# A change to a kernel

A Trainium2 kernel in raw Bass. Each change is traced through the code before it is run; then its result is given, and at the end why.

## The inputs

From the reference program:

~~~python
D_MODEL = 1024
BATCH = 1
SEQ = 256
DEPTH = 2
CTX_LEN = 256
GRID_W = 64
RET_HEADS = 4
RET_DK = 128
RET_DV = 128
RET_W = RET_HEADS * RET_DV
RET_CHUNK = 128
NA_HEADS = 8
NA_DH = 64
NA_W = NA_HEADS * NA_DH
NA_WIN_ROWS = 8
NA_WIN_COLS = 16
NA_ROW_BLOCK = 8
GQA_HEADS = 8
GQA_KV_HEADS = 2
GQA_DH = 64
GQA_W = GQA_HEADS * GQA_DH
GQA_KV_W = GQA_KV_HEADS * GQA_DH
Q_BLOCK = 128
ROPE_THETA = 10000.0
EPS = 1e-6
N_BRANCH = 3
IN_SPLITS = (RET_W, RET_W, RET_W, RET_W, NA_W, NA_W, NA_W, NA_W, GQA_W, GQA_KV_W, GQA_KV_W, GQA_W, N_BRANCH * D_MODEL)
IN_COLS = 4 * RET_W + 4 * NA_W + 2 * GQA_W + 2 * GQA_KV_W + N_BRANCH * D_MODEL
N_MIXERS = 2
N_A = (DEPTH + 1) // 2
N_B = DEPTH // 2
D_FF = 2816
LRU_WIDTH = D_MODEL
LRU_HEADS = 16
LRU_HEAD_DIM = LRU_WIDTH // LRU_HEADS
LRU_C = 8.0
CONV_WIDTH = 4
SG_WIDTH = D_MODEL
SG_HEADS = 8
SG_HEAD_DIM = SG_WIDTH // SG_HEADS
CHUNK = 128
NORM_EPS = 1e-6
_drawn_inputs = setup_inputs
def setup_inputs(seed=0):
    out = dict(first_inputs(seed))
    for name, value in second_inputs(seed + 1).items():
        if name != "x":
            out[name + "_2"] = value
    return out
def setup_inputs(seed=0):
    import zlib
    import numpy as np
    out = dict(_drawn_inputs(seed))
    spreads = {}
    factors = {'norm_w': 2.894,
     'ret_gn_w': 5.487,
     'na_rpb': 8.0,
     'q_norm_w': 8.0,
     'k_norm_w': 8.0,
     'rec_gate_a_b_2': 60.81,
     'rec_gate_x_b_2': 32.919,
     'sg_v_norm_2': 3.601}
    for name, (base, spread) in spreads.items():
        noise = np.random.default_rng([zlib.crc32(name.encode()), seed]).standard_normal(out[name].shape)
        drawn = base * np.exp(spread * noise) if base else spread * noise
        out[name] = jnp.asarray(drawn.astype(out[name].dtype))
    for name, factor in factors.items():
        out[name] = (out[name] * factor).astype(out[name].dtype)
    return out
~~~

## The kernel

This version passes the check below. Parts that the changes do not touch are left out, as marked.

~~~python
from contextlib import ExitStack
import numpy as np
import concourse.bass as bass
from concourse import mybir
F32 = mybir.dt.float32
F32R = mybir.dt.float32r
ALU = mybir.AluOpType
ACT = mybir.ActivationFunctionType
AX_X = mybir.AxisListType.X
P = 128
D = 1024
KC = D // P
SEQ = 256
BOTH = 2 * SEQ
DEPTH = 2
GRID_W = 64
# ... lines 17 to 20 left out
DH = 64
# ... lines 22 to 24 left out
EPS = 1e-6
RAW = 6
SPLIT = 3
AHEAD = 2
IN_AT = dict(zip(
    "rq rk rv rg nq nk nv ng gq gk gv gg mg".split(),
    np.cumsum([0, 512, 512, 512, 512, 512, 512, 512, 512, 512, 128, 128, 512]).tolist(),
))
# ... lines 33 to 56 stand in the diff
                out += [("mg", layer, 2 * q), ("mg", layer, 2 * q + 1), ("w_ret_o", layer, q)]
# ... lines 58 to 60 left out
    for layer in range(DEPTH):
# ... lines 62 to 74 left out
NT = len(TILES)
# ... lines 76 to 84 left out
        cols = slice(P * n, P * n + P)
        if kind == "ada":
            out[t] = a["ada_w"][layer][P * which[1]:P * which[1] + P, D * n:D * n + D]
        elif kind in ("gq", "gg"):
            out[t] = column_tile(a["w_in"][layer], IN_AT[kind] + GQA_COLS[n])
        elif kind in IN_AT:
# ... lines 91 to 93 left out
        elif kind in ("w_na_o", "w_ret_o"):
# ... lines 95 to 97 left out
        elif kind in ("ffn_g", "ffn_u"):
# ... lines 99 to 125 left out
def lay_out_params(a):
    rows = {
# ... lines 128 to 136 left out
        "rec_gate_x_b": by_partition(a["rec_gate_x_b_2"].reshape(1, -1)),
# ... lines 138 to 150 stand in the diff
    pos = np.where(((p % DH) < 32)[:, None], (t // GRID_W)[None], (t % GRID_W)[None]).astype(np.float32)
    ang = (pos * freqs[p % 16][:, None]).astype(np.float32)
    sign = np.where(p % 32 < 16, -1.0, 1.0)[:, None]
# ... lines 154 to 162 stand in the diff
    return np.concatenate([rows[n].astype(np.float32) for n, _ in CONSTS], axis=1)
def lay_out_bias(rpb):
    pad = np.pad(rpb, ((0, 0), (0, 0), (0, 0), (GRID_W - 16, GRID_W - 16)))
    shifted = np.stack([pad[..., GRID_W - 1 - q:2 * GRID_W - 1 - q] for q in range(GRID_W)], axis=3)
    by_row = np.stack([shifted[:, :, 5 - r:11 - r] for r in range(2)], axis=2)
# ... lines 168 to 180 stand in the diff
        self.br, self.branch, self.c, self.cols = br, branch, c, cols
        self.dc, self.evac, self.f, self.first_half = dc, evac, f, first_half
        self.g, self.gate, self.h, self.half_n = g, gate, h, half_n
        self.hp, self.j, self.job, self.k = hp, j, job, k
        self.key_at, self.keys, self.layer, self.live = key_at, keys, layer, live
        self.m, self.m_n, self.mixer, self.norm = m, m_n, mixer, norm
        self.o_use, self.outs, self.part, self.s_use = o_use, outs, part, s_use
        self.slot, self.sq, self.src, self.t = slot, sq, src, t
        self.t_use, self.t_uses, self.tile, self.turn = t_use, t_uses, tile, turn
        self.u, self.up, self.what = u, up, what
class Schedule:
    def __init__(self):
        self.steps = []
        self.counts = {}
        self.uses = {}
        self.tile = 0
        self.half = 0
        self.background = []
        self.due = []
        self.section = None
        self.bn = 0
    def count(self, kind):
        n = self.counts.get(kind, 0)
        self.counts[kind] = n + 1
        return n
    def use(self, bank):
        n = self.uses.get(bank, 0)
        self.uses[bank] = n + 1
        return n
    def add(self, kind, **fields):
        step = Step(kind=kind, n=self.count(kind), **fields)
        self.steps.append(step)
        return step
# ... lines 214 to 216 left out
    def fill(self, slots=1):
# ... lines 218 to 223 left out
    def later(self, parts, add_step):
        self.due.append([parts, add_step])
# ... lines 226 to 233 left out
    def product(self, what, src, n, blocks=KC, parts=(3, 3, 2), **fields):
        kind = TILES[self.tile][0]
        assert kind == what, (kind, what, self.tile)
        first_half = blocks < KC and self.half == 0
        job = Step(kind="job", n=self.use("G"), tile=self.tile, src=src, cols=n, blocks=blocks, what=what,
                   first_half=first_half, half_n=self.count("half") if first_half else None, **fields)
        base = 0 if blocks == KC else 4 * self.half
        if base == 0:
            self.split_ahead(self.tile)
        at = 0
# ... lines 244 to 253 left out
def schedule_layer(s, layer, h_norm):
    live = BOTH if layer == 0 else SEQ
    blocks = live // P
    groups = []
    first = {"h": h_norm}
# ... lines 259 to 261 left out
        return s.product(what, n=n, **src())
# ... lines 263 to 265 left out
        job = proj(name, BOTH)
# ... lines 267 to 275 left out
        job = proj(name, live)
# ... lines 277 to 279 left out
        g.slot = g.n % 2
# ... lines 281 to 283 left out
        units = []
# ... lines 285 to 292 left out
        g.units = units
        g.last_unit = units[-1]
        def slot(i):
            def run():
                if i < len(units):
                    u = units[i]
                    u.s_use = s.use("S")
                    s.add("scores", u=u)
                if 0 <= i - 1 < len(units):
                    u = units[i - 1]
                    u.t_use = s.use("T")
                    s.add("turn_probs", u=u)
                if 0 <= i - 2 < len(units):
                    u = units[i - 2]
                    u.o_use = s.use("O")
                    s.add("values", u=u)
            return run
        slots = [slot(i) for i in range(len(units) + 2)]
# ... lines 311 to 315 left out
    def turn_out(g):
        g.out = s.add("turn_out", g=g, m=s.use("M"))
    def retention_units(g):
        def decay():
            g.decay = s.add("decay", g=g)
        def slot(j):
            def run():
                cols = live if j >= 2 else SEQ
                st = s.add("ret_scores", g=g, j=j, cols=cols, s_use=s.use("S"))
                g.last_scores = st
            return run
# ... lines 327 to 333 stand in the diff
        key("nk", g)
        value("nv", g)
        query("nq", g)
        gate("ng", g)
# ... lines 338 to 344 stand in the diff
            ada_tile(s, section, k)
        del ada[:count]
# ... lines 347 to 359 left out
    def merge(branch, q, last_out):
        br = ("na", "ret", "gqa").index(branch)
        mg = []
# ... lines 363 to 368 stand in the diff
            job = s.product(f"w_{branch}_o", n=live, src=f"o_{branch}", blocks=4, norm=None, parts=None,
                            outs=last_out)
            st = s.add("merge", job=job, dc=dc, br=br, gate=mg[i], cols=live,
                       add_n=s.count("add") if br else None, m_n=s.count("m") if br == 2 else None)
            merged["mg"][dc % 2] = st
    na = [g for g in groups if g.branch == "na"]
# ... lines 375 to 379 left out
    def norm_job(name, g, what, n):
# ... lines 381 to 388 stand in the diff
                g.k_rot = rot
            else:
# ... lines 391 to 397 stand in the diff
        norm_job("gq", g, "query", live)
# ... lines 399 to 409 left out
    norm = new_norm(s, live if layer == 0 else SEQ)
    for dc in range(KC):
        job = s.product("w_out", n=live, src="m", norm=None)
# ... lines 413 to 415 left out
        norm.cols = BOTH
    return norm
def ada_tile(s, section, k):
# ... lines 419 to 424 left out
    if k == KC - 1:
# ... lines 426 to 428 left out
        def turn():
            done.m = s.use("M")
# ... lines 431 to 437 stand in the diff
    norm.units.append(st)
# ... lines 439 to 444 left out
    split = norm.how == "ada"
    st = s.add("normed", norm=norm, k=k, f=s.count("f") if split or norm.how == "out" else None,
               h=s.count("h") if split else None, t_use=s.use("T") if norm.how == "out" else None)
    norm.chunks.append(st)
    return st
def build_schedule():
# ... lines 451 to 457 left out
    norm = new_norm(s, BOTH)
# ... lines 459 to 476 stand in the diff
        follow(s, norm, q, [None] * (2 * q) + ups)
    for layer in range(DEPTH):
        norm = schedule_ffn(s, norm, "h", ("mix_norm", layer))
# ... lines 480 to 492 stand in the diff
    ups = []
# ... lines 494 to 499 left out
def schedule_recurrent(s, norm, weight):
# ... lines 501 to 507 stand in the diff
    s.add("rec_gates", c=KC - 1, s_use=s.use("S"))
    for n in range(KC):
        job = s.product("rec_y", n=SEQ, src="h", norm=None)
# ... lines 511 to 526 left out
def schedule_spatial(s, norm, weight):
# ... lines 528 to 530 left out
    def mix(c):
        s.add("sg_mix", c=c, turn=turns[c], s_use=s.use("S"))
    vnorm = new_norm(s, SEQ, "v", ("sg_v_norm", 0))
# ... lines 534 to 547 stand in the diff
# ... lines 548 to 555 left out
    norm = new_norm(s, SEQ, "h", weight)
    ups = []
    for n in range(KC):
        job = s.product(what, n=SEQ, src="mix", norm=None, mixer=mixer)
# ... lines 560 to 567 left out
def block_kernel(nc, weights, params, consts, tokens, rpb, gate_a, gate_x, spatial, spatial_b, out):
# ... lines 569 to 571 left out
    with ctx:
        def sb(name, shape, dt=F32, stack=None):
            return (stack or ctx).enter_context(nc.sbuf_tensor(name, shape, dt))
        def sem(name):
            return ctx.enter_context(nc.semaphore(name))
# ... lines 577 to 586 left out
        ada = sb("ada", [P, DEPTH, 24, 2])
# ... lines 588 to 593 stand in the diff
        lam = sb("lam", [P, 3, KC])
        square = sb("square", [P, 2, BOTH])
# ... lines 596 to 600 left out
        def C_(name):
            at = CONST_AT[name]
            return con[:, at:at + dict(CONSTS)[name]]
# ... lines 604 to 610 left out
        bias = hb("bias", [P, 2, 2, 6 * GRID_W])
# ... lines 612 to 624 left out
        head_rows = k_s
# ... lines 626 to 629 left out
        hb("reserved", [P, 8 * BOTH + 6 * BOTH + 12 * P + BOTH])
        half_tanh, head_sq = scaled[:, 0, :], scaled[:, 1, :]
        merge_tanh = hb("merge_tanh", [P, 2, BOTH])
        ada_rows = merge_tanh[0:4, :, :].rearrange("p a b -> p (a b)")
        work = hb("work", [P, 4, BOTH])
        probs, probs_t = work[:, 0:2, :], work[:, 2:4, :]
        abs_dif = hb("abs_dif", [P, 3 * P])
# ... lines 637 to 640 left out
# ... lines 641 to 646 stand in the diff
# ... lines 647 to 667 left out
        bank = [ctx.enter_context(nc.psum_tensor(f"bank{i}", [P, 512], F32)) for i in range(8)]
        G, S, T, O, M = bank[0:2], bank[2:4], bank[4:6], bank[6], bank[7]
# ... lines 670 to 672 left out
        tile_used = sem("tile_used")
# ... lines 674 to 678 left out
        m_full, m_free = sem("m_full"), sem("m_free")
# ... lines 680 to 686 stand in the diff
# ... lines 687 to 690 left out
# ... lines 691 to 697 stand in the diff
# ... lines 698 to 732 left out
        def rstd_of(norm):
            return scaled[:, 1, 0:SEQ] if norm.how == "v" else rstd[:, 0:norm.cols]
        def g_buf(g, which):
            if which == "q":
                return q_s[:, g.slot, :]
            if g.branch in ("gqa", "gqa_kv"):
                return k_g[:, :] if which == "k" else v_g[:, :, :]
            return k_s[:, g.slot, :] if which == "k" else v_s[:, g.slot, :, :]
# ... lines 741 to 773 left out
        def _(pool):
# ... lines 775 to 799 left out
            def ret_out_step(st):
                nb = st.g.blocks
                pool.wait_ge(bn_step, st.bn_at + 2 * nb + 1)
# ... lines 803 to 809 stand in the diff
# ... lines 810 to 814 left out
            def spatial_weights_step(st):
# ... lines 816 to 821 stand in the diff
                pool.wait_ge(squared, st.n + 1)
                n = st.blocks * st.norm.cols
                if st.add_n:
                    pool.wait_ge(sq_added, st.add_n)
                pool.tensor_tensor(sum_sq[:, 0:n], sum_sq[:, 0:n], square_of(st), ALU.add).then_inc(sq_added, 1)
# ... lines 827 to 833 stand in the diff
# ... lines 834 to 840 left out
            def mixer_parameters(st):
                if st.n % 2:
                    return
                pool.wait_ge(h_lo_ready, st.norm.chunks[KC - 1].h + 1)
                if st.n == 0:
                    pool.memset(gate_w[:, :, :, :], 0.0).then_inc(mix_zero, 1)
                    pool.wait_ge(mix_zero, 1)
                    for i, w in enumerate((gate_a, gate_x)):
                        halves = w.rearrange("(n two) i j -> two i n j", two=2)
                        for j in range(2):
                            at = slice(DH * j, DH * j + DH)
                            pool.dma_start(gate_w[at, i, :, at], halves[j]).then_inc(mix_landed, 16)
                else:
                    pool.dma_start(ws[:, :, :], spatial.rearrange("h p q -> p h q")).then_inc(mix_landed, 16)
                    rows = spatial_b.rearrange("h p -> (h p)").partition_broadcast(P)
                    pool.dma_start(ws_b[:, :, :].rearrange("p h q -> p (h q)"), rows).then_inc(mix_landed, 16)
# ... lines 857 to 860 left out
            def rec_root_step(st):
                pool.wait_ge(root_out, st.n + 1)
# ... lines 863 to 869 stand in the diff
                if st.kind == "scores" and st.u.bias:
# ... lines 871 to 874 left out
        def _(act):
# ... lines 876 to 898 left out
            def ada_rows_step(st):
                u = st.u
                if u.n:
                    act.wait_ge(m_full, last["section"].m + 1)
                last["section"] = u
                for j, use in enumerate(u.t_uses):
                    if j == 0:
                        act.wait_ge(t_full, use + 1)
                    else:
                        act.wait_ge(tile_used, u.tile + 1)
                    nc.scalar.activation(ada_rows[:, 512 * j:512 * j + 512], T[use % 2][0:4, :], ACT.Copy)\
                        .then_inc(t_free[use % 2], 1)
            def split(t, r, t_static=None):
                base = 0 if r is None else r * RAW
                act.wait_ge(raw_landed[t % RAW], 16 * (t // RAW + 1) if r is None else r * 16 + 16 * (t // RAW + 1))
                if t >= SPLIT:
                    act.wait_ge(tile_used, base + (t - SPLIT + 1))
                nc.scalar.activation(w_hi[:, t % SPLIT, :], raw[:, t % RAW, :], ACT.Copy).then_inc(hi_ready, 1)
            def turn_in_step(st):
# ... lines 918 to 920 left out
                nc.scalar.activation(x[:, st.k, :], T[st.t_use % 2][:, :], ACT.Copy).then_inc(t_free[st.t_use % 2], 1)
            def square_step(st):
                act.wait_ge(*residual_ready(st.up, st.k))
                if st.add_n is not None and st.add_n >= 2:
                    act.wait_ge(sq_added, st.add_n - 1)
                c, n = st.norm.cols, st.blocks
# ... lines 927 to 936 stand in the diff
# ... lines 937 to 1013 left out
            def head_evacuate_step(st):
                n = st.cols
                act.wait_ge(*complete(st.job))
                if st.n >= 1:
                    act.wait_ge(rot_done, st.n)
                nc.scalar.activation(head_rows[:, st.n % 2, 0:n], G[st.job.n % 2][:, 0:n], ACT.Copy)\
# ... lines 1020 to 1029 stand in the diff
                    cnt = 0 if r is None else r * 2
                    act.wait_ge(gate_scaled, cnt + (FC * f + i + 1))
                    nc.scalar.activation(silu_g[:, i % 2, :], silu_g[:, i % 2, :], ACT.Silu).then_inc(silu_ready, 1)
                def hid(i, r=None):
                    cnt = 0 if r is None else r * 2
                    act.wait_ge(hid_ready, cnt + (FC * f + i + 1))
                    nc.scalar.activation(hid_hi[:, i % 2, :], hidden[:, i % 2, :], ACT.Copy).then_inc(hid_hi_ready, 1)
                def round_(i, r=None):
# ... lines 1038 to 1041 left out
                    silu(i + 1, r)
# ... lines 1043 to 1049 stand in the diff
                peeled = 2 if t0 + 3 * FC == NT else 0
# ... lines 1051 to 1095 left out
            def sg_turn_step(st):
                act.wait_ge(t_full, st.t_use + 1)
                nc.scalar.activation(sg_vt[:, st.c % 2, :], T[st.t_use % 2][:, 0:SEQ], ACT.Copy)\
# ... lines 1099 to 1109 stand in the diff
            for st in steps:
# ... lines 1111 to 1113 left out
        def _(dve):
# ... lines 1115 to 1140 left out
            def ada_turn_step(st):
# ... lines 1142 to 1146 left out
                dve.tensor_tensor(ada[:, u.layer, KC * u.c:KC * u.c + KC, :],
                                  M[:, 0:2 * KC].rearrange("p (k j) -> p k j", j=2), b, ALU.add).then_inc(m_free, 1)
# ... lines 1149 to 1151 left out
            def ada_scale_step(st):
                at = PARAM_AT["norm_w"] + KC * st.layer
                dve.wait_ge(m_free, ada_m[st.layer])
                for j in range(2):
                    dve.scalar_tensor_tensor(out=ada_a[:, :, j], in0=ada[:, st.layer, KC:2 * KC, j], scalar=1.0,
# ... lines 1157 to 1164 stand in the diff
                dve.wait_ge(h_hi_ready, st.h + 1)
                dve.scalar_tensor_tensor(out=h_lo[:, k, 0:SEQ], in0=x[:, k, 0:SEQ], scalar=norm_weight(st.norm, k),
                                         in1=h_hi[:, k, 0:SEQ].bitcast(F32), op0=ALU.mult, op1=ALU.subtract)\
# ... lines 1168 to 1174 stand in the diff
# ... lines 1175 to 1180 left out
# ... lines 1181 to 1187 stand in the diff
                    if k == 0:
# ... lines 1189 to 1307 left out
            def ret_out_step(st):
# ... lines 1309 to 1316 left out
                dve.tensor_scalar(ret_rs[:, 0:nb], mean_var[:, 0:nb, 1], EPS, None, ALU.add).then_inc(bn_step, 1)
                dve.wait_ge(ret_pow, st.n + 1)
                for b in range(nb):
                    ins = dve.tensor_scalar(out_rows[:, b, :], O[:, P * b:P * b + P],
# ... lines 1321 to 1338 stand in the diff
                dve.wait_ge(m_free, st.m + 1)
                dve.tensor_tensor(dst[:, 0:SEQ], head_rows[:, st.n % 2, 0:SEQ], head_sq[:, 0:SEQ], ALU.add).then_inc(rot_done, 1)
            def ffn_step(st):
# ... lines 1342 to 1370 left out
                    mult(i + 1, r)
# ... lines 1372 to 1378 stand in the diff
                peeled = 2 if t0 + 3 * FC == NT else 0
# ... lines 1380 to 1459 left out
            run = {"split": lambda st: split(st.t), "turn_in": turn_in_step, "ada_turn": ada_turn_step,
                   "ada_scale": ada_scale_step, "rms": rms_step, "normed": normed_step, "value_turn": value_turn_step,
                   "split_x": split_x_step, "rec_y": rec_y_step, "sg_v": sg_v_step, "sg_u": sg_u_step,
# ... lines 1463 to 1469 stand in the diff
                if st.kind in run:
                    run[st.kind](st)
        @block.tensor
        def _(pe):
# ... lines 1474 to 1525 left out
            def ada_turn_step(st):
                u = st.u
                for use in u.t_uses:
                    pe.wait_ge(*t_out(use))
                pe.wait_ge(m_free, u.m)
                for k in range(KC):
                    ins = nc.tensor.matmul(M[:, 2 * k:2 * k + 2], ada_rows[:, P * k:P * k + P], C_("parts")[0:4, :],
                                           start=True, stop=True)
                ins.then_inc(m_full, 1)
            m_waited, mix_waited = [0], [0]
            def m_base(job):
                return 0 if job.tile < TILES.index(("w_out", 1, 0)) else KC
            def turn_in_step(st):
# ... lines 1539 to 1542 left out
                for b in range(4):
# ... lines 1544 to 1557 stand in the diff
                    return
# ... lines 1559 to 1564 left out
            def value_turn_step(st):
                pe.wait_ge(*evacuated(st.evac.job))
                pe.wait_ge(m_free, st.m)
# ... lines 1568 to 1622 left out
            def ret_out_step(st):
                g = st.g
                pe.wait_ge(*s_out(g.last_scores.s_use))
                pe.wait_ge(m_free, g.v_turn.m + 1)
# ... lines 1627 to 1635 left out
# ... lines 1636 to 1645 stand in the diff
            def ffn_step(st):
                f, t0, norm = st.n, st.t, st.norm
                def up(i, which, r=None, first=False):
                    t = t0 + ffn_tile(which, i)
                    base, cnt = (0, 0) if r is None else (r * 6, r * 2)
                    pe.wait_ge(lo_ready, base + (t + 1))
# ... lines 1652 to 1674 left out
                def round_(i, r=None):
                    up(i + 1, "g", r)
# ... lines 1677 to 1684 stand in the diff
                    round_(2, r)
                down(FC - 1, last=True)
            def rec_gates_step(st):
# ... lines 1688 to 1718 left out
            run = {"product": product_step, "ada_tile": ada_tile_step, "ada_turn": ada_turn_step, "turn_in": turn_in_step, "rms": rms_step,
# ... lines 1720 to 1726 stand in the diff
                    run[st.kind](st)
def kernel(**inputs):
# ... lines 1729 to 1744 left out
    args = [nc.dram_tensor(f"in_{n}", v.shape, F32, kind="ExternalInput").ap() for n, v in arrays.items()]
    args.append(nc.dram_tensor("out", (SEQ, D), F32, kind="ExternalOutput").ap())
# ... lines 1747 to 1749 left out
~~~

## The check

Each version is built for the chip and then run in the instruction-level simulator with its race detector on. The run must end, and the outputs must be finite and agree with the reference within bounds. A version can fail by a data race, a semaphore race, a deadlock, NaN or inf, wrong values, a read of memory that it has not written, or a refusal by the build. The simulator fills memory that was never written with NaN and refuses most reads of bytes that still belong to an earlier tile.

## Change 1, to the kernel above

~~~diff
--- before.py
+++ after.py
@@ -33,24 +33,27 @@
 GQA_COLS = [np.r_[DH * c:DH * c + DH, DH * (c + 4):DH * (c + 4) + DH] for c in range(4)]
 ADA_FIRST = [(0, 0), (0, 1)]
 ADA_BESIDE = [(0, 2), (1, 0), (1, 1), (1, 2)]
-ADA_SLOTS = [0] * 4 + [3, 3, 2] * 4
+ADA_SLOTS = [0] * 4 + [1] * 12 + [2] * 10
 def tile_order():
     out = [("ada", layer, section, k) for layer, section in ADA_FIRST for k in range(KC)]
     for layer in range(DEPTH):
         ada = [("ada", *section, k) for section in ADA_BESIDE for k in range(KC)] if layer == 0 else []
-        slots = list(ADA_SLOTS)
+        slots = list(ADA_SLOTS) if layer == 0 else [0] * len(ADA_SLOTS)
+        def beside(tile):
+            count = slots.pop(0)
+            found = [tile] + ada[:count]
+            del ada[:count]
+            return found
         for c in range(4):
             for n, name in enumerate(("nk", "nv", "nq", "ng")):
                 out.append((name, layer, c))
         for h in range(4):
             for n, name in enumerate(("rk", "rv", "rq", "rg")):
-                out.append((name, layer, h))
-                count = slots.pop(0)
-                out += ada[:count]
-                del ada[:count]
+                out += beside((name, layer, h))
         for q in range(4):
-            out += [("mg", layer, KC + 2 * q), ("mg", layer, KC + 2 * q + 1), ("w_na_o", layer, q)]
-        out += [("gk", layer, 0), ("gv", layer, 0)]
+            out += beside(("mg", layer, KC + 2 * q)) + beside(("mg", layer, KC + 2 * q + 1))
+            out.append(("w_na_o", layer, q))
+        out += beside(("gk", layer, 0)) + beside(("gv", layer, 0))
         for c in range(4):
             out += [("gq", layer, c), ("gg", layer, c)]
             for q in {0: [], 1: [0], 2: [1], 3: [2, 3]}[c]:
@@ -138,13 +141,13 @@
         "rec_lambda": by_partition(a["rec_lambda_2"]), "sg_v_norm": by_partition(a["sg_v_norm_2"]),
     }
     return np.ascontiguousarray(np.concatenate([rows[n] for n, _ in PARAMS], axis=1))
-CONSTS = [("ident", P), ("mean_all", P), ("mean_head", P), ("swap", P), ("cos", SEQ), ("sin", SEQ),
-          ("dif", 3 * P), ("window", GRID_W), ("parts", 2)]
+CONSTS = [("ident", P), ("swap", P), ("cos", SEQ), ("sin", SEQ),
+          ("dif", 3 * P), ("window", GRID_W), ("parts", 2), ("ones", 1),
+          ("heads", 2)]
 CONST_AT = dict(zip([n for n, _ in CONSTS], np.cumsum([0] + [w for _, w in CONSTS]).tolist()))
 NCONST = sum(w for _, w in CONSTS)
 def shape_tables():
     p = np.arange(P)
-    head = (p[:, None] // DH == p[None, :] // DH)
     partner = np.where(p % 32 < 16, p + 16, p - 16)
     t = np.arange(SEQ)
     freqs = (np.float32(10000.0) ** (-np.arange(16, dtype=np.float32) / 16)).astype(np.float32)
@@ -154,9 +157,9 @@
     qc, kc = (p % GRID_W)[:, None], np.arange(GRID_W)[None]
     start = np.clip(qc - 8, 0, GRID_W - 16)
     rows = {
-        "ident": np.eye(P), "mean_all": np.full((P, P), 1.0 / D), "mean_head": head / DH,
-        "swap": (p[:, None] == partner[None, :]), "cos": np.cos(ang), "sin": np.sin(ang) * sign,
+        "ident": np.eye(P), "swap": (p[:, None] == partner[None, :]), "cos": np.cos(ang), "sin": np.sin(ang) * sign,
         "dif": np.arange(3 * P)[None] - P - p[:, None],
+        "ones": np.full((P, 1), 1.0 / D), "heads": (p[:, None] // DH == np.arange(2)[None]) / DH,
         "parts": (p[:, None] % 2 == np.arange(2)[None]),
         "window": np.where((kc >= start) & (kc < start + 16), 0.0, -1e30),
     }
@@ -168,13 +171,14 @@
     by_row = by_row.reshape(DEPTH, NA_HEADS // 2, 2, 2, 6, GRID_W, GRID_W)
     return by_row.transpose(0, 1, 3, 5, 2, 4, 6).reshape(DEPTH, NA_HEADS // 2, P, 2, 6 * GRID_W)
 class Step:
-    def __init__(self, kind, n, chunks=None, first=None, last=None, units=None, how=None, up_n=None, add_n=None, at=None, b=None, base=None, before=None, bias=None, blocks=None,
+    def __init__(self, kind, n, rows=None, m_spread=None, spread=None, chunks=None, first=None, last=None, units=None, how=None, up_n=None, add_n=None, at=None, b=None, base=None, before=None, bias=None, blocks=None,
                  bn_at=None, br=None, branch=None, c=None, cols=None, dc=None, evac=None, f=None,
                  first_half=None, g=None, gate=None, h=None, half_n=None, hp=None, j=None, job=None, k=None,
                  key_at=None, keys=None, layer=None, live=None, m=None, m_n=None, mixer=None, norm=None,
                  o_use=None, outs=None, part=None, s_use=None, slot=None, sq=None, src=None, t=None,
                  t_use=None, t_uses=None, tile=None, turn=None, u=None, up=None, what=None):
         self.kind, self.n = kind, n
+        self.rows, self.m_spread, self.spread = rows, m_spread, spread
         self.chunks, self.first, self.last, self.units, self.how, self.up_n = chunks, first, last, units, how, up_n
         self.add_n, self.at, self.b, self.base = add_n, at, b, base
         self.before, self.bias, self.blocks, self.bn_at = before, bias, blocks, bn_at
@@ -327,7 +331,7 @@
         def out():
             g.ret_out = s.add("ret_out", g=g, o_use=s.use("O"), bn_at=s.bn)
             s.bn += 2 * blocks + 1
-        return [decay] + [slot(j) for j in range(4)] + [out, rest, rest, lambda: turn_out(g)]
+        return [decay] + [slot(j) for j in range(4)] + [out, rest, lambda: turn_out(g)]
     for c in range(4):
         g = new_group("na", c)
         g.bias = s.add("bias", g=g)
@@ -338,7 +342,7 @@
         s.drain()
         s.background = softmax_units(g)
     ada = [(section, k) for section in ADA_BESIDE for k in range(KC)] if layer == 0 else []
-    slots = list(ADA_SLOTS)
+    slots = list(ADA_SLOTS) if ada else [0] * len(ADA_SLOTS)
     def ada_tiles():
         count = slots.pop(0)
         for section, k in ada[:count]:
@@ -363,6 +367,8 @@
         for dc in (2 * q, 2 * q + 1):
             job = proj("mg", live)
             mg.append(s.add("merge_gate", job=job, slot=dc % 2, before=merged["mg"][dc % 2], cols=live))
+            if branch == "na":
+                ada_tiles()
         if branch == "gqa":
             s.drain()
         for i, dc in enumerate((2 * q, 2 * q + 1)):
@@ -381,8 +387,12 @@
         job = proj(name, n)
         evac = s.add("head_evacuate", job=job, what=what, g=g, cols=n)
         def norm():
-            st = s.add("head_norm", job=job, what=what, g=g, cols=n, m=s.use("M"), evac=evac)
-            s.later(3, lambda: rotate(st))
+            st = s.add("head_norm", job=job, what=what, g=g, cols=n, m=s.use("M"), evac=evac,
+                       rows=s.count("rows"))
+            s.later(1, lambda: spread(st))
+        def spread(st):
+            st.spread = s.add("head_spread", norm=st, g=g, what=what, cols=n, m=s.use("M"))
+            s.later(1, lambda: rotate(st))
         def rotate(st):
             rot = s.add("rotate", norm=st, g=g, what=what, m=s.use("M"))
             if what == "key":
@@ -391,7 +401,9 @@
                 g.q_rot = rot
         s.later(1, norm)
     norm_job("gk", kv, "key", BOTH)
+    ada_tiles()
     value("gv", kv)
+    ada_tiles()
     for c in range(4):
         g = new_group("gqa", c)
         g.kv = kv
@@ -431,7 +443,11 @@
             s.add("ada_turn", u=done)
         s.later(2, turn)
 def new_norm(s, cols, how=None, weight=None):
-    return Step("norm", s.count("norm"), cols=cols, m=s.use("M"), how=how, layer=weight, units=[], chunks=[])
+    return Step("norm", s.count("norm"), cols=cols, how=how, layer=weight, units=[], chunks=[])
+def rms(s, norm):
+    norm.m, norm.rows = s.use("M"), s.count("rows")
+    s.add("rms", norm=norm)
+    norm.m_spread = s.use("M")
 def square(s, norm, k, chunks, up):
     st = s.add("square", norm=norm, k=k, blocks=chunks, up=up, first=not norm.units,
                add_n=s.count("sq_add") if norm.units else None)
@@ -459,18 +475,18 @@
     for k in range(KC):
         square(s, norm, k, 1, ups[k])
         ada_tile(s, ADA_FIRST[1], k)
-    s.add("rms", norm=norm)
+    rms(s, norm)
     s.turn_due()
     for layer in range(DEPTH):
         if layer:
-            s.add("rms", norm=norm)
+            rms(s, norm)
         norm.how, norm.layer = "ada", layer
         s.add("ada_scale", layer=layer)
         for k in range(KC):
             normed(s, norm, k)
         norm = schedule_layer(s, layer, norm)
     norm.how, norm.layer = "residual", ("final_norm_w", 0)
-    s.add("rms", norm=norm)
+    rms(s, norm)
     before, norm = norm, new_norm(s, SEQ, "h", ("ffn1_norm", 0))
     for q in range(KC // 2):
         ups = [normed(s, before, k) for k in (2 * q, 2 * q + 1)]
@@ -480,13 +496,15 @@
         mixer = schedule_recurrent if layer == 0 else schedule_spatial
         norm = mixer(s, norm, ("ffn2_norm", layer))
         norm = schedule_ffn(s, norm, *((("h", ("ffn1_norm", 1))) if layer == 0 else ("out", ("final_norm", 0))))
-    s.add("rms", norm=norm)
+    rms(s, norm)
     for k in range(KC):
         normed(s, norm, k)
     s.add("store")
     assert s.tile == NT
     return s
 def schedule_ffn(s, norm, how, weight):
+    norm.m, norm.rows = s.use("M"), s.count("rows")
+    norm.m_spread = s.use("M")
     ffn = s.add("ffn", t=s.tile, norm=norm, job=s.uses["G"], s_use=s.uses["S"])
     s.tile += 3 * FC
     after = new_norm(s, SEQ, how, weight)
@@ -501,7 +519,7 @@
     for n in range(KC):
         job = s.product("rec_r", n=SEQ, src="h", norm=norm if n == 0 else None)
         if n == 0:
-            s.add("rms", norm=norm)
+            rms(s, norm)
         s.add("conv", job=job, c=n, norm=norm)
         if n >= 1:
             s.add("rec_gates", c=n - 1, s_use=s.use("S"))
@@ -534,14 +552,14 @@
     for n in range(KC):
         job = s.product("sg_v", n=SEQ, src="h", norm=norm if n == 0 else None)
         if n == 0:
-            s.add("rms", norm=norm)
+            rms(s, norm)
         square(s, vnorm, n, 1, s.add("sg_v", job=job, c=n, norm=norm))
         if n == 4:
             s.add("spatial_weights", t_uses=[s.use("T"), s.use("T")])
     for n in range(KC):
         job = s.product("sg_u", n=SEQ, src="h", norm=None)
         if n == 0:
-            s.add("rms", norm=vnorm)
+            rms(s, vnorm)
         s.add("sg_u", job=job, c=n)
         normed(s, vnorm, n)
         if n >= 1:
@@ -588,6 +606,7 @@
         ada_a = sb("ada_a", [P, KC, 2])
         eps = sb("eps", [P, 1])
         neg_half = sb("neg_half", [P, 1])
+        stats = sb("stats", [P, 2, 8])
         log_g = sb("log_g", [P, 3, 16])
         gn_half = sb("gn_half", [P, 8])
         q_norm = sb("q_norm", [P, 2])
@@ -641,6 +660,7 @@
         hybrid.close()
         branch_sum = square
         sum_sq = scaled[:, 0, :]
+        row_mean, row_rstd = stats[:, 0, :], stats[:, 1, :]
         silu_g = sb("silu_g", [P, 2, SEQ])
         hidden = sb("hidden", [P, 2, SEQ])
         hid_hi = sb("hid_hi", [P, 2, SEQ], F32R)
@@ -680,7 +700,7 @@
         par_landed, con_landed, tok_landed = sem("par_landed"), sem("con_landed"), sem("tok_landed")
         set_up_dve, set_up_act, set_up_pool = sem("set_up_dve"), sem("set_up_act"), sem("set_up_pool")
         squared, sq_added = sem("squared"), sem("sq_added")
-        rstd_ready = sem("rstd_ready")
+        rstd_rows = sem("rstd_rows")
         f_ready, shifted, h_hi_ready, h_lo_ready = sem("f_ready"), sem("shifted"), sem("h_hi_ready"), sem("h_lo_ready")
         renormed, a_ready = sem("renormed"), sem("a_ready")
         bias_landed, bias_ready = [sem("bias_landed0"), sem("bias_landed1")], sem("bias_ready")
@@ -691,7 +711,7 @@
         decay_cut = sem("decay_cut")
         bn_step, ret_pow = sem("bn_step"), sem("ret_pow")
         o_hi_ready, o_lo_ready = sem("o_hi_ready"), sem("o_lo_ready")
-        head_rstd, qk_normed, cos_ready, rot_done = sem("head_rstd"), sem("qk_normed"), sem("cos_ready"), sem("rot_done")
+        cos_ready, rot_done = sem("cos_ready"), sem("rot_done")
         added = sem("added")
         m_hi_ready, m_lo_ready = sem("m_hi_ready"), sem("m_lo_ready")
         residual_half = sem("residual_half")
@@ -803,7 +823,7 @@
                 half = neg_half[:, 0:1].to_broadcast([P, nb])
                 pool.tensor_tensor(ret_rs[:, 0:nb], ret_rs[:, 0:nb], half, ALU.pow).then_inc(ret_pow, 1)
             def rotate_step(st):
-                pool.wait_ge(qk_normed, st.n + 1)
+                pool.wait_ge(m_free, st.norm.spread.m + 1)
                 dst = g_buf(st.g, "k" if st.what == "key" else "q")
                 pool.tensor_tensor(head_rows[:, st.n % 2, 0:SEQ], dst[:, 0:SEQ], C_("cos"), ALU.mult).then_inc(cos_ready, 1)
             def merge_step(st):
@@ -816,6 +836,14 @@
                 pool.wait_ge(mix_landed, 6 * 16)
                 pool.affine_select(out=ws[:, :, :], in_=ws[:, :, :], compare_op=ALU.is_ge, fill=0.0, base=0,
                                    pattern=[[0, KC], [-1, P]], channel_multiplier=1).then_inc(ws_cut, 1)
+            def row_rstd_of(m, n):
+                pool.wait_ge(m_free, m + 1)
+                pool.tensor_tensor(row_rstd[:, 0:n], row_mean[:, 0:n], neg_half[:, 0:1].to_broadcast([P, n]), ALU.pow)\
+                    .then_inc(rstd_rows, 1)
+            def rms_step(st):
+                row_rstd_of(st.norm.m, st.norm.cols // P)
+            def head_norm_step(st):
+                row_rstd_of(st.m, 2 * st.cols // P)
             def square_step(st):
                 if st.first:
                     return
@@ -827,7 +855,8 @@
             def ffn_step(st):
                 mixer_parameters(st)
                 f = st.n
-                pool.wait_ge(rstd_ready, st.norm.n + 1)
+                row_rstd_of(st.norm.m, SEQ // P)
+                pool.wait_ge(m_free, st.norm.m_spread + 1)
                 def scale_silu(i, r=None):
                     cnt = 0 if r is None else r * 2
                     pool.wait_ge(silu_ready, cnt + (FC * f + i + 1))
@@ -863,7 +892,7 @@
                 pool.wait_ge(gated_ready, st.n + 1)
                 v = g_x[:, st.c, :]
                 pool.tensor_tensor(v, v, th[:, st.c, :], ALU.mult).then_inc(bx_ready, 1)
-            run = {"square": square_step, "bias": bias_step, "decay": decay_step, "ret_out": ret_out_step,
+            run = {"square": square_step, "rms": rms_step, "head_norm": head_norm_step, "bias": bias_step, "decay": decay_step, "ret_out": ret_out_step,
                    "rotate": rotate_step, "merge": merge_step, "spatial_weights": spatial_weights_step,
                    "ffn": ffn_step, "rec_gates": rec_gates_step, "rec_root": rec_root_step}
             for st in steps:
@@ -927,10 +956,6 @@
                 src = sg_v[:, st.k:st.k + n, :] if st.norm.how == "v" else x[:, st.k:st.k + n, 0:c]
                 nc.scalar.activation(square_of(st).rearrange("p (a b) -> p a b", a=n), src, ACT.Square)\
                     .then_inc(squared, 1)
-            def rms_step(st):
-                norm = st.norm
-                act.wait_ge(m_full, norm.m + 1)
-                nc.scalar.activation(rstd_of(norm), M[:, 0:norm.cols], ACT.Sqrt, bias=eps[:, 0:1]).then_inc(m_free, 1)
             def split_x_step(st):
                 act.wait_ge(*residual_ready(st.up, st.k))
                 nc.scalar.activation(h_hi[:, st.k, 0:SEQ], x[:, st.k, 0:SEQ], ACT.Copy, scale=norm_weight(st.norm, st.k))\
@@ -1020,10 +1045,6 @@
                     .then_inc(head_copied, 1)
                 nc.scalar.activation(head_sq[:, 0:n], G[st.job.n % 2][:, 0:n], ACT.Square)\
                     .then_inc(g_free[st.job.n % 2], 1)
-            def head_norm_step(st):
-                n = st.cols
-                act.wait_ge(m_full, st.m + 1)
-                nc.scalar.activation(head_sq[:, 0:n], M[:, 0:n], ACT.Sqrt, bias=eps[:, 0:1]).then_inc(m_free, 1)
             def ffn_step(st):
                 f, t0 = st.n, st.t
                 def silu(i, r=None):
@@ -1043,7 +1064,6 @@
                     if r is not None or a + 4 < NT:
                         split(a + 4, r)
                 split(t0 + 2, None)
-                rms_step(st)
                 split(t0 + 3, None)
                 silu(0)
                 round_(0)
@@ -1099,11 +1119,11 @@
                     .then_inc(t_free[st.t_use % 2], 1)
             def sg_mix_step(st):
                 mix_split(st.c, KC + st.n)
-            run = {"split": split_step, "ada_rows": ada_rows_step, "turn_in": turn_in_step, "square": square_step, "rms": rms_step,
+            run = {"split": split_step, "ada_rows": ada_rows_step, "turn_in": turn_in_step, "square": square_step,
                    "normed": normed_step, "evacuate": evacuate_step, "value_rows": value_rows_step,
                    "gate": gate_step, "merge_gate": merge_gate_step, "merge": merge_step, "scores": scores_step,
                    "turn_probs": turn_probs_step, "turn_out": turn_out_step, "decay": decay_step,
-                   "head_evacuate": head_evacuate_step, "head_norm": head_norm_step, "ffn": ffn_step,
+                   "head_evacuate": head_evacuate_step, "ffn": ffn_step,
                    "rec_gates": rec_gates_step, "split_x": split_x_step, "rec_decay": rec_decay_step, "rec_root": rec_root_step,
                    "rec_out": rec_out_step, "sg_v": sg_v_step, "sg_u": sg_u_step, "sg_turn": sg_turn_step,
                    "sg_mix": sg_mix_step}
@@ -1157,8 +1177,14 @@
                                              in1=par[:, at:at + KC], op0=ALU.add, op1=ALU.mult).then_inc(a_ready, 1)
             def rms_step(st):
                 norm = st.norm
-                dve.wait_ge(m_free, norm.m + 1)
-                dve.reciprocal(rstd_of(norm), rstd_of(norm)).then_inc(rstd_ready, 1)
+                mean_rows_of(norm.m, norm.rows, norm.cols // P)
+                dve.wait_ge(m_full, norm.m_spread + 1)
+                dve.tensor_copy(rstd_of(norm), M[:, 0:norm.cols]).then_inc(m_free, 1)
+            def mean_rows_of(m, rows, n):
+                dve.wait_ge(m_full, m + 1)
+                if rows:
+                    dve.wait_ge(rstd_rows, rows)
+                dve.tensor_scalar(row_mean[:, 0:n], M[:, 0:n], EPS, None, ALU.add).then_inc(m_free, 1)
             def split_x_step(st):
                 k = st.k
                 dve.wait_ge(*residual_ready(st.up, k))
@@ -1168,7 +1194,7 @@
                     .then_inc(h_lo_ready, 1)
             def scaled_product(st, dst, norm=None):
                 if norm is not None:
-                    dve.wait_ge(rstd_ready, norm.n + 1)
+                    dve.wait_ge(m_free, norm.m_spread + 1)
                 dve.wait_ge(*complete(st.job))
                 dve.tensor_tensor(dst, G[st.job.n % 2][:, 0:SEQ], rstd[:, 0:SEQ], ALU.mult)\
                     .then_inc(g_free[st.job.n % 2], 1)
@@ -1181,7 +1207,7 @@
             def normed_step(st):
                 norm, k, c = st.norm, st.k, st.norm.cols
                 if k == 0:
-                    dve.wait_ge(rstd_ready, norm.n + 1)
+                    dve.wait_ge(m_free, norm.m_spread + 1)
                 if st.h is not None and k >= 2:
                     dve.wait_ge(h_lo_ready, st.h - 1)
                 if norm.how == "ada":
@@ -1321,18 +1347,18 @@
                                             mean_var[:, b, 0:1], ret_rs[:, b:b + 1], ALU.subtract, ALU.mult)
                 ins.then_inc(o_free, 1)
             def head_norm_step(st):
-                n = st.cols
-                dve.wait_ge(m_free, st.m + 1)
-                dve.reciprocal(head_sq[:, 0:n], head_sq[:, 0:n]).then_inc(head_rstd, 1)
-            def rotate_step(st):
-                n, norm = st.norm.cols, st.norm
+                mean_rows_of(st.m, st.rows, 2 * st.cols // P)
+            def head_spread_step(st):
+                n, norm = st.cols, st.norm
                 dst = g_buf(st.g, "k" if st.what == "key" else "q")
                 at = PARAM_AT["k_norm_w"] + st.g.layer
                 w = par[:, at:at + 1] if st.what == "key" else q_norm[:, st.g.layer:st.g.layer + 1]
-                dve.wait_ge(head_rstd, norm.n + 1)
+                dve.wait_ge(m_full, st.m + 1)
                 dve.wait_ge(head_copied, norm.n + 1)
-                dve.scalar_tensor_tensor(out=dst[:, 0:n], in0=head_rows[:, norm.n % 2, 0:n], scalar=w, in1=head_sq[:, 0:n],
-                                         op0=ALU.mult, op1=ALU.mult).then_inc(qk_normed, 1)
+                dve.scalar_tensor_tensor(out=dst[:, 0:n], in0=head_rows[:, norm.n % 2, 0:n], scalar=w, in1=M[:, 0:n],
+                                         op0=ALU.mult, op1=ALU.mult).then_inc(m_free, 1)
+            def rotate_step(st):
+                dst = g_buf(st.g, "k" if st.what == "key" else "q")
                 dve.wait_ge(m_full, st.m + 1)
                 dve.tensor_tensor(head_sq[:, 0:SEQ], M[:, 0:SEQ], C_("sin"), ALU.mult).then_inc(m_free, 1)
                 dve.wait_ge(cos_ready, st.n + 1)
@@ -1372,7 +1398,7 @@
                 split(t0 + 2)
                 rms_step(st)
                 split(t0 + 3)
-                dve.wait_ge(rstd_ready, st.norm.n + 1)
+                dve.wait_ge(m_free, st.norm.m_spread + 1)
                 gate(0)
                 mult(0)
                 round_(0)
@@ -1463,7 +1489,7 @@
                    "ffn_residual": ffn_residual_step, "gate": gate_step, "merge": merge_step, "gated_residual": gated_residual_step,
                    "plain_residual": plain_residual_step, "scores": scores_step, "turn_probs": turn_probs_step,
                    "values": values_step, "turn_out": turn_out_step, "ret_scores": ret_scores_step,
-                   "ret_out": ret_out_step, "head_norm": head_norm_step, "rotate": rotate_step, "ffn": ffn_step,
+                   "ret_out": ret_out_step, "head_norm": head_norm_step, "head_spread": head_spread_step, "rotate": rotate_step, "ffn": ffn_step,
                    "conv": conv_step_dve, "rec_decay": rec_decay_step, "rec_scan": rec_scan_step,
                    "rec_out": rec_out_step, "spatial_weights": spatial_weights_step, "sg_mix": sg_mix_step}
             for st in steps:
@@ -1544,14 +1570,24 @@
                     ins = nc.tensor.transpose(T[st.t_use % 2][:, P * b:P * b + P], tok[:, b, P * st.k:P * st.k + P], ident)
                 ins.then_inc(t_full, 1)
             def rms_step(st):
-                norm = st.norm
-                c, units = norm.cols, norm.units
-                pe.wait_ge(sq_added, units[-1].add_n + 1)
+                norm_mean(st.norm)
+                norm_spread(st.norm)
+            def norm_mean(norm):
+                c, halves = norm.cols, norm.units[0].blocks
+                pe.wait_ge(sq_added, norm.units[-1].add_n + 1)
                 if norm.m:
                     pe.wait_ge(m_free, norm.m)
-                for j in range(units[0].blocks):
-                    ins = nc.tensor.matmul(M[:, 0:c], C_("mean_all"), sum_sq[:, c * j:c * j + c], start=(j == 0),
-                                           stop=(j == units[0].blocks - 1))
+                for b in range(c // P):
+                    for j in range(halves):
+                        ins = nc.tensor.matmul(M[:, b:b + 1], sum_sq[:, c * j + P * b:c * j + P * b + P], C_("ones"),
+                                               start=(j == 0), stop=(j == halves - 1))
+                ins.then_inc(m_full, 1)
+            def norm_spread(norm):
+                pe.wait_ge(rstd_rows, norm.rows + 1)
+                pe.wait_ge(m_free, norm.m_spread)
+                for b in range(norm.cols // P):
+                    ins = nc.tensor.matmul(M[:, P * b:P * b + P], row_rstd[:, b:b + 1].to_broadcast([P, P]), ident,
+                                           start=True, stop=True)
                 ins.then_inc(m_full, 1)
             def normed_step(st):
                 if st.norm.how != "out":
@@ -1636,10 +1672,20 @@
             def head_norm_step(st):
                 pe.wait_ge(*evacuated(st.job))
                 pe.wait_ge(m_free, st.m)
-                nc.tensor.matmul(M[:, 0:st.cols], C_("mean_head"), head_sq[:, 0:st.cols], start=True, stop=True)\
-                    .then_inc(m_full, 1)
+                for b in range(st.cols // P):
+                    ins = nc.tensor.matmul(M[:, 2 * b:2 * b + 2], head_sq[:, P * b:P * b + P], C_("heads"), start=True,
+                                           stop=True)
+                ins.then_inc(m_full, 1)
+            def head_spread_step(st):
+                pe.wait_ge(rstd_rows, st.norm.rows + 1)
+                pe.wait_ge(m_free, st.m)
+                for b in range(st.cols // P):
+                    for j in range(2):
+                        w = row_rstd[:, 2 * b + j:2 * b + j + 1].to_broadcast([P, DH])
+                        ins = nc.tensor.matmul(M[DH * j:DH * j + DH, P * b:P * b + P], w, ident, start=True, stop=True)
+                ins.then_inc(m_full, 1)
             def rotate_step(st):
-                pe.wait_ge(qk_normed, st.n + 1)
+                pe.wait_ge(m_free, st.norm.spread.m + 1)
                 pe.wait_ge(m_free, st.m)
                 dst = g_buf(st.g, "k" if st.what == "key" else "q")
                 nc.tensor.matmul(M[:, 0:SEQ], C_("swap"), dst[:, 0:SEQ], start=True, stop=True).then_inc(m_full, 1)
@@ -1677,8 +1723,9 @@
                     up(i + 1, "u", r)
                     down(i, r)
                 up(0, "g", first=True)
-                rms_step(st)
+                norm_mean(norm)
                 up(0, "u")
+                norm_spread(norm)
                 round_(0)
                 with pe.Fori(0, (FC - 2) // 2) as r:
                     round_(1, r)
@@ -1720,7 +1767,7 @@
                    "normed": normed_step, "value_turn": value_turn_step, "scores": scores_step,
                    "turn_probs": turn_probs_step, "values": values_step, "turn_out": turn_out_step,
                    "ret_scores": ret_scores_step, "ret_out": ret_out_step, "head_norm": head_norm_step,
-                   "rotate": rotate_step, "ffn": ffn_step, "rec_gates": rec_gates_step,
+                   "head_spread": head_spread_step, "rotate": rotate_step, "ffn": ffn_step, "rec_gates": rec_gates_step,
                    "spatial_weights": spatial_weights_step, "sg_turn": sg_turn_step, "sg_mix": sg_mix_step}
             for st in steps:
                 if st.kind in run:
~~~

### Trace

1. Hunks in order.
- `ADA_SLOTS` and `tile_order`: ada tiles now also follow the na `mg`, `gk` and `gv` tiles.
- CONSTS: `mean_all` and `mean_head` go; `ones` and `heads` arrive.
- Step fields: `rows`, `m_spread`, `spread`.
- `retention_units`: one `rest` fewer.
- `schedule_layer`: `ada_tiles()` after each na `merge_gate`, after gk and after gv; head norms split into norm, spread and rotate.
- `new_norm` no longer takes an M use; `rms` takes two.
- `stats` [P,2,8] holds `row_mean` and `row_rstd`; `rstd_ready`, `head_rstd` and `qk_normed` become `rstd_rows` and counts of `m_free`.
- Pool gains the pow steps, ACT loses its Sqrt steps, DVE gains the mean add and spread copy, and PE gains thin matmuls.

2. Tile counts. Slots: 4+12+10 = 26. Uses: 16 ret tiles, 8 na `mg` tiles, gk and gv = 26. Ada tiles: 12·1 + 10·2 = 32 = 4 sections · 8. The schedule emits mg, gate, ada, mg, gate, ada, w_na_o, and `tile_order` gives mg+ada, mg+ada, w_na_o. Layer 1 pops zeros. The assertion `kind == what` is satisfied at these places.

3. Mean matmul. `M[:, b:b+1]` takes `sum_sq` [128,128] as stationary and `ones` [128,1] as moving, giving token sums over D. For c=512, b=0..3, one block. For c=256 with two halves, j=0 starts and j=1 accumulates before the next b starts. The Trainium skill's page on PSUM says that a starting matmul clears the bank's written bits but not its data, so column 0, already complete, survives column 1's start. Clean.

4. Spread matmul. Stationary `row_rstd[:, b:b+1]` broadcast gives L[k,m]=r[k]; with `ident`, out[m,n]=r[n]. For heads, b<4 and j<2 give stats columns 2b+j up to 7, which is the width 8 of `stats`. Outputs start at partitions 0 and 64, matching the head split p//64. The two j groups lie in different quadrants, and no group accumulates.

5. Can `row_mean` or `row_rstd` be overwritten early? DVE waits `rstd_rows >= rows` before writing `row_mean`, so the previous Pool read is done. Pool waits `m_free >= m+1`; that use of M follows the previous norm's spread on the in-order PE for rms. For heads, spread is queued one part after norm, and the next head job's norm must wait for its own product and part. No overlap shows.

6. Consumers of `rstd`. `scaled_product`, `normed` and the Pool ffn wait `m_free >= m_spread+1`, which the DVE copy increments. In ffn, PE runs mean, `up(0,"u")`, spread, and DVE runs `rms_step` before `gate(0)`. If `up(0,"u")` needs a G bank, it is the second of a pair, so it need not wait for the gate. No cycle appears. DVE's spread takes one PSUM and one SBUF tensor, which is legal; Pool touches only SBUF.

7. Removed waits. ACT's `m_free` increments in rms and head_norm are replaced one for one by `mean_rows_of`, and each spread adds one M use and one increment. `qk_normed` becomes `m_free >= spread.m+1`, incremented by the instruction that writes `dst`. Balanced.

8. T banks for ada. `u.t_uses` holds the two T uses of a section. The ret and merge phases use S, O and M in the printed units, while softmax units use T. The first four slots are 0, covering the last na group's units. The last section ends after gv, before gq starts softmax units. That part holds.

9. Where do the sections end now? Section (0,2) takes the first 8 single slots. Section (1,0) takes the remaining 4 singles and the 4 tiles at na q=0, so k=7 falls straight after the second `mg` of q=0. Section (1,1) takes q=1 and q=2 and ends straight after the second `mg` of q=2. Section (1,2) takes q=3, gk and gv.

10. What does a section's end write? `ada_rows_step` copies T into `ada_rows[:, 512*j:512*j+512]`, and `ada_rows = merge_tanh[0:4, :, :].rearrange("p a b -> p (a b)")`. Both slots of `merge_tanh`, partitions 0 to 3, all 1024 columns, are replaced. Before the change every section of `ADA_BESIDE` ended among the ret tiles, before any merge gate was live.

11. Are gates live at that point? At q=0 the queue is: merge_gate dc=0 in slot 0, 2 ada tiles, merge_gate dc=1 in slot 1, 2 ada tiles with section (1,0) ended, then the w_na_o product and `merge` with `gate=mg[0]`, then `mg[1]`. The body of `merge_gate_step` is left out; its `slot=dc % 2`, its `before` field and the two-slot buffer indicate that it fills `merge_tanh`. The step that adds `ada_rows` is left out too, but it sits in lines 426 to 428 under `if k == KC - 1:`, because the printed `turn` adds only `ada_turn`. So the copy comes between gate and merge.

12. Does a wait save the gates? `ada_rows_step` waits for `m_full` of the former section, `t_full` and `tile_used` only. None concerns merges, and merges of this q are queued later anyway. On ACT, a strict FIFO, the ada copy follows both gate writes. The merge then reads ada partial rows instead of tanh on partitions 0..3 for dc=0 and 1, and again for dc=4 and 5 at q=2.

13. Race or merely wrong? The merge reads G, so VectorE multiplies. With AHEAD = 2, the product of w_na_o at tile w queues the split of w+2 after the ada copy on ACT. DVE's low split of w+2 presumably waits for `hi_ready` from it before the merge; its body is left out. That chain orders the read after the copy, so the detector would have nothing to report there, and stale content is certain. If the split is queued otherwise, that chain does not hold.

14. The other direction: could the q=1 gate overwrite `ada_rows` before PE's `ada_turn` reads it? `later(2, turn)` falls due within the next product's parts, and merge_gate waits for its own later job's completion on in-order PE. That direction closes.

15. Size of the error. 16 of 1024 channels have their na gate replaced by modulation sums in the first layer, for all 512 columns, and later layers mix them. Values stay finite: the rows were copied from written PSUM.

16. Weighing. The arithmetic and M accounting hold. The buffer shared by `ada_rows` and `merge_tanh` is clobbered on every schedule at q=0 and q=2. The forecast is wrong values first, with a data race as the alternative.

Verdict before the run: it gives wrong values (chance of passing: 12 in 100).

### Result

The version failed with a data race.

~~~text
RaceCondition: Single-core race (core 0)
WRITE(merge_tanh) without proper synchronization with prior op WRITE(merge_tanh) which is Activation instruction #241, but this WRITE is only synchronized with Activation instructions through #240.
Prior Instruction I-1197 : ACT Activation wait:S[tile_used]>=64 out=[dt.float32@merge_tanh_set+512:[[1024, 128], [1, 512]]] in=[dt.float32@bank1_set:[[512, 128], [1, 512]], 0, 0.5, 0] func=ActivationFunctionType.Tanh  update:S[g_free1]++1
Current Instruction I-1208 : ACT Activation wait:S[tile_used]>=66 out=[dt.float32@merge_tanh_set+512:[[1024, 4], [1, 512]]] in=[dt.float32@bank5_set:[[512, 4], [1, 512]], 0, 1, 0] func=ActivationFunctionType.Copy  update:S[t_free1]++1
~~~

## Trying a fix

Steps 10 to 12 found it: I-1197 (`tile_used` 64) writes the gate into slot 1, `merge_tanh+512`, and I-1208 (`tile_used` 66) copies a section's rows over it. A repair must end no section between gate and merge; redistributed `ADA_SLOTS` does so without more SBUF.

~~~diff
--- before.py
+++ after.py
@@ -34,5 +34,5 @@
 ADA_FIRST = [(0, 0), (0, 1)]
 ADA_BESIDE = [(0, 2), (1, 0), (1, 1), (1, 2)]
-ADA_SLOTS = [0] * 4 + [1] * 12 + [2] * 10
+ADA_SLOTS = [0] * 4 + [2] * 12 + [0] * 2 + [1] * 8
 def tile_order():
     out = [("ada", layer, section, k) for layer, section in ADA_FIRST for k in range(KC)]
~~~

There remain 26 slots and 32 tiles. Sections end after `rg` of heads 1, 2 and 3, and after `gv`. The `gk` and `gv` products reuse both G banks of the last na merges, so the final copy should follow their reads, if `merge` frees G as it reads `merge_tanh`. That body is left out. Norm rows and M counts are still untested beyond this point, but their arithmetic looks sound. Chance of passing: 77 in 100.

The patched version passed the check.

The run confirms that the redistributed slots remove the race; the patched version was not run on a chip. This cures the fault, since no copy falls between gate and merge. "A repair must end no section between gate and merge" is too strong: separate rows for `ada_rows`, if SBUF has room for them, would also keep the copy off the gates. The first two `mg` slots lose their ada tiles. That `merge` frees G as it reads `merge_tanh` was a guess at a left-out body.

## Why change 1 failed

The deciding rule comes from the message: queue order on ScalarE does not by itself order these two SBUF writes. The Tanh signals a G counter, while the copy waits on `tile_used` for ada matmuls that write T. Their body is left out, but the message shows that the copy's waits reach only through Activation #240, and the Tanh is #241. Before the change, the last section's copy preceded the first gate.

A chip would be harmed too, even with the writes in order, if the left-out body of `merge` reads `merge_tanh`, as step 12 infers: the merge would read modulation sums (not run).

The trace in hindsight. Steps 9 to 12 found the right buffer, alias and moment. Step 12 went wrong in using "On ACT, a strict FIFO, the ada copy follows both gate writes" as an order between the writes. It listed the copy's waits but asked only whether they protect the merge, never whether they prove the preceding Tanh complete.

Step 13 then tested only VectorE's later read against the copy, built a chain through the split that it called presumable, and concluded that the detector "would have nothing to report". The write against write pair was never tested. Step 16 ranked wrong values first on that basis, although the check stops at the race before any comparison.

The clobbering that step 12 also places at q=2 is consistent with the printed slots (not run). The patched version removes it at both places, because three sections end among the ret tiles and the last after `gv`.

To carry over. When a change moves a write into an aliased buffer, test it against the previous write on the same engine as well as against readers, and ask which counter proves that write complete. Queue order alone did not satisfy this checker, even where the overwrite is also a logical fault.
